# A change to a kernel

A Trainium2 kernel in raw Bass. Each change is traced through the code before it is run; then its result is given, and at the end why.

## The inputs

From the reference program:

~~~python
D_MODEL = 1024
BATCH = 1
SEQ = 1024
DEPTH = 1
CHUNK = 64
Q_BLOCK = 128
EPS = 1e-6
GLA_HEADS = 4
GLA_DK = 64
GLA_DV = 128
GLA_RANK = 16
GLA_TAU = 16.0
SB_HEADS = 8
SB_DH = 64
MEM_LEN = 256
MEM_HEADS = 4
MEM_DH = D_MODEL // MEM_HEADS
PEER_HEADS = 8
PEER_NKEYS = 128
PEER_N = PEER_NKEYS * PEER_NKEYS
PEER_DQ = 256
PEER_TOPK = 16
PEER_TOK_BLOCK = 128
GLA_QK = GLA_HEADS * GLA_DK
GLA_V = GLA_HEADS * GLA_DV
SB_W = SB_HEADS * SB_DH
MIX_W = GLA_V + SB_W
_SPLIT_SIZES = (GLA_QK, GLA_QK, GLA_V, GLA_V, GLA_RANK, SB_W, SB_W, SB_W)
IN_COLS = sum(_SPLIT_SIZES)
kernel_name = "hybrid_gla_stickbreak_peer_block"
_drawn_inputs = setup_inputs
def setup_inputs(seed: int = 0) -> dict:
    key = jax.random.key(seed)
    ks = jax.random.split(key, 24)
    nrm = jax.random.normal
    f32 = jnp.float32
    L, D = DEPTH, D_MODEL
    def gain(k, shape):
        return 1.0 + 0.02 * nrm(k, shape, f32)
    return {
        "x": nrm(ks[0], (BATCH, SEQ, D), f32),
        "mem": nrm(ks[1], (BATCH, MEM_LEN, D), f32),
        "g_mix": gain(ks[2], (L, D)),
        "w_in": nrm(ks[3], (L, D, IN_COLS), f32) * D ** -0.5,
        "w_alpha_up": nrm(ks[4], (L, GLA_RANK, GLA_QK), f32) * GLA_RANK ** -0.5,
        "b_alpha": 0.1 * nrm(ks[5], (L, GLA_QK), f32),
        "g_gla_out": gain(ks[6], (L, GLA_DV)),
        "w_out": nrm(ks[7], (L, MIX_W, D), f32) * MIX_W ** -0.5,
        "g_mem_q": gain(ks[8], (L, D)),
        "g_mem_kv": gain(ks[9], (L, D)),
        "w_mq": nrm(ks[10], (L, D, D), f32) * D ** -0.5,
        "w_mkv": nrm(ks[11], (L, D, 2 * D), f32) * D ** -0.5,
        "w_mo": nrm(ks[12], (L, D, D), f32) * D ** -0.5,
        "g_ffn": gain(ks[13], (L, D)),
        "w_pq": nrm(ks[14], (L, D, PEER_HEADS * PEER_DQ), f32) * D ** -0.5,
        "sub_keys": nrm(ks[15], (L, PEER_HEADS, 2, PEER_NKEYS, PEER_DQ // 2), f32) * (PEER_DQ // 2) ** -0.5,
        "peer_u": nrm(ks[16], (L, PEER_N, D), f32) * D ** -0.5,
        "peer_v": nrm(ks[17], (L, PEER_N, D), f32) * (PEER_HEADS * PEER_TOPK) ** -0.5,
        "g_final": gain(ks[18], (D,)),
    }
def setup_inputs(seed=0):
    import zlib
    import numpy as np
    out = dict(_drawn_inputs(seed))
    spreads = {}
    factors = {'g_mix': 2.894,
     'b_alpha': 3.241,
     'g_gla_out': 6.735,
     'g_mem_q': 8.0,
     'g_mem_kv': 8.0,
     'g_ffn': 64.0,
     'g_final': 8.446}
    for name, (base, spread) in spreads.items():
        noise = np.random.default_rng([zlib.crc32(name.encode()), seed]).standard_normal(out[name].shape)
        drawn = base * np.exp(spread * noise) if base else spread * noise
        out[name] = __import__('jax').numpy.asarray(drawn.astype(out[name].dtype))
    for name, factor in factors.items():
        out[name] = (out[name] * factor).astype(out[name].dtype)
    return out
~~~

## The kernel

This version passes the check below. Parts that the changes do not touch are left out, as marked.

~~~python
from contextlib import ExitStack
import concourse.bass as bass
from concourse import mybir
F32 = mybir.dt.float32
F32R = mybir.dt.float32r
U32 = mybir.dt.uint32
ALU = mybir.AluOpType
ACT = mybir.ActivationFunctionType
AX = mybir.AxisListType.X
ds = bass.ds
P = 128
SEQ = 1024
D = 1024
KT = D // P
NB = SEQ // P
HALF = 512
# ... lines 17 to 24 left out
PH, NKEYS, TOPK = 8, 128, 16
# ... lines 26 to 29 left out
class Chain:
    def __init__(self, eng, sem):
        self.eng, self.sem, self.n = eng, sem, 0
    def __call__(self, ins):
        self.n += 1
        ins.then_inc(self.sem, 1)
        self.eng.wait_ge(self.sem, self.n)
    def restart(self):
        self.eng.sem_clear(self.sem)
        self.n = 0
def wait_alone(co, eng, sem, value):
    eng.wait_ge(sem, value)
    eng.sem_inc(co.steps, 1)
# ... lines 43 to 61 left out
    def sb(self, name, shape, dt=F32, ctx=None):
        return (ctx or self.ctx).enter_context(self.nc.sbuf_tensor(name, shape, dt))
# ... lines 64 to 85 left out
def rstd_steps(link, nc, ms, v, t, y):
    for _ in range(2):
        link(nc.vector.tensor_tensor(t, y, y, ALU.mult))
        link(nc.vector.tensor_tensor(t, t, v, ALU.mult))
        link(nc.vector.tensor_scalar(t, t, -0.5, 1.5, ALU.mult, ALU.add))
        link(nc.vector.tensor_tensor(y, y, t, ALU.mult))
def norm_phase(co, name, tok, nb, gain, feat, rstd, loads=()):
    nc = co.nc
    sem = lambda n: co.sem(f"{name}_{n}")
    landed = [sem(f"landed{i}") for i in range(len(loads))]
    sums_a, var_ready, guess_ready, rstd_ready = sem("sums_a"), sem("var_ready"), sem("guess_ready"), sem("rstd_ready")
    scaled, turned, gained, hi_ready, act_done, done = (sem("scaled"), sem("turned"), sem("gained"), sem("hi_ready"),
                                                        sem("act_done"), sem("done"))
    parted = sem("parted")
    per = nb // max(1, len(loads))
    S = 2
    hi, lo = feat
    with ExitStack() as cx:
        ms = co.sb(f"{name}_ms", [P, nb], ctx=cx)
        var = co.sb(f"{name}_var", [P, nb], ctx=cx)
        tmp = co.sb(f"{name}_tmp", [P, nb], ctx=cx)
# ... lines 107 to 109 left out
        junk = [cx.enter_context(nc.psum_tensor(f"{name}_junk{j}", [P, D], F32)) for j in range(2)]
# ... lines 111 to 177 left out
    def __init__(self, co, name, ctx, n, per, piece, raw_slots=4, U=4):
        self.co, self.n, self.per, self.piece, self.R, self.U = co, n, per, piece, raw_slots, U
        sem = lambda what: co.nc.alloc_semaphore(name=f"{name}_{what}")
        self.landed = [sem(f"landed{j}") for j in range(raw_slots)]
        self.hi_ready, self.ready, self.used = sem("hi_ready"), sem("ready"), sem("used")
        self.raw = co.sb(f"{name}_raw", [P, raw_slots, KT * P], ctx=ctx)
        self.hi = co.sb(f"{name}_hi", [P, 2, KT * P], F32R, ctx=ctx)
        self.lo = co.sb(f"{name}_lo", [P, 2, KT * P], F32R, ctx=ctx)
        self.fetched = False
    def ahead(self):
        self.co.upcoming = self
# ... lines 189 to 198 left out
        U, R, n = self.U, self.R, self.n
# ... lines 200 to 268 left out
def token_gemm_phase(co, name, act_t, nb, w, evac, loads=(), beside=None):
# ... lines 270 to 277 left out
    with ExitStack() as cx:
        banks = [cx.enter_context(nc.psum_tensor(f"{name}_bank{j}", [P, HALF], F32)) for j in range(nb)]
# ... lines 280 to 330 left out
def decay_phase(co, act_t, w_alr, w_up, b_alpha, decay):
# ... lines 332 to 334 left out
    gate_ready, log_ready, reset_ready, done, act_done = (sem("gate_ready"), sem("log_ready"), sem("reset_ready"),
                                                         sem("done"), sem("act_done"))
    split = sem("split")
    with ExitStack() as cx:
# ... lines 339 to 342 left out
        gate = co.sb("decay_gate", [P, 2, SEQ], ctx=cx)
# ... lines 344 to 347 left out
        pr = cx.enter_context(nc.psum_tensor("decay_pr", [P, SEQ], F32))
        pg = cx.enter_context(nc.psum_tensor("decay_pg", [P, 2, SEQ], F32))
# ... lines 350 to 407 left out
def gla_phase(co, feat, tok, decay, act_t, w, out):
    nc = co.nc
    sem = lambda n: co.sem(f"gla_{n}")
    args, exps, operands, values = sem("args"), sem("exps"), sem("operands"), sem("values")
    scores, turned, turned_sb, masked = sem("scores"), sem("turned"), sem("turned_sb"), sem("masked")
    sums, state_ready, o_full, o_free = sem("sums"), sem("state_ready"), sem("o_full"), sem("o_free")
    done, act_done, consts = sem("done"), sem("act_done"), sem("consts")
# ... lines 415 to 418 left out
    with ExitStack() as cx:
# ... lines 420 to 433 left out
        ps = lambda n, shape: cx.enter_context(nc.psum_tensor(n, shape, F32))
# ... lines 435 to 610 left out
def gla_norm_phase(co, heads, tok, ms, gain, mix_t):
    nc = co.nc
    sem = lambda n: co.sem(f"glanorm_{n}")
    var_ready, guess_ready, gate_ready, scaled, turned, done, act_done, loaded, free = (
        sem("var_ready"), sem("guess_ready"), sem("gate_ready"), sem("scaled"), sem("turned"), sem("done"),
        sem("act_done"), sem("loaded"), sem("free"))
    hi_ready = sem("hi_ready")
    R = NB * GLA_HEADS
    with ExitStack() as cx:
        small = co.sb("glanorm_small", [P, 4, R], ctx=cx)
        g = co.sb("glanorm_gain", [P, 1], ctx=cx)
        pt = [cx.enter_context(nc.psum_tensor(f"glanorm_pt{j}", [P, GLA_HEADS, P], F32)) for j in range(2)]
        block = cx.enter_context(nc.Block())
        _, var, tmp, rstd = (small[:, j, :] for j in range(4))
        gate = tok[:, T_OG - 1, :, :]
# ... lines 626 to 632 left out
        def _(dve):
# ... lines 634 to 642 left out
            for b in range(NB):
                dve.wait_ge(gate_ready, b + 1)
                for h in range(GLA_HEADS):
                    oh = heads[:, 0, b, h * GLA_DV:(h + 1) * GLA_DV]
                    last = nc.vector.scalar_tensor_tensor(oh, oh, rstd[:, b * GLA_HEADS + h:b * GLA_HEADS + h + 1],
# ... lines 648 to 654 left out
        def _(pe):
            for b in range(NB):
# ... lines 657 to 659 left out
                for h in range(GLA_HEADS):
                    last = nc.tensor.transpose(pt[b % 2][:, h, :], heads[:, 0, b, h * P:(h + 1) * P], co.ident[:, :])
                last.then_inc(turned, 1)
        @block.scalar
        def _(act):
# ... lines 665 to 672 left out
            for b in range(NB):
                act.wait_ge(turned, b + 1)
                nc.scalar.activation(mix_t[0][:, 0:GLA_HEADS, b * P:(b + 1) * P], pt[b % 2][:, :, :], ACT.Copy,
                                     scale=g[:, 0:1]).then_inc(hi_ready, 1)
    co.end_phase()
def stick_phase(co, feat, tok, spare, mix_t, negtri, negone):
# ... lines 679 to 683 left out
    q_ready, k_ready, v_ready, act_done, hi_ready = sem("q_ready"), sem("k_ready"), sem("v_ready"), sem("act_done"), sem("hi_ready")
# ... lines 685 to 687 left out
    S = 4
    rounds = [[(1, j)] for j in range(2 * QB - 1, QB - 1, -1)] + [[(1, j), (0, j)] for j in range(QB - 1, -1, -1)]
    work = [(h, th, j, max(0, j - QB * th) * P) for r in rounds for th, j in r for h in range(2)]
    before = [max([n for n in range(m) if work[n][:2] == w[:2]], default=m - 2) for m, w in enumerate(work)]
# ... lines 692 to 695 left out
    ended = [w[:2] for w in work if w[2] == 0]
# ... lines 697 to 700 left out
    with ExitStack() as cx:
# ... lines 702 to 710 left out
        pz = [cx.enter_context(nc.psum_tensor(f"stick_pz{j}", [P, HALF], F32)) for j in range(S)]
        po = [[cx.enter_context(nc.psum_tensor(f"stick_po{h}{j}", [P, HALF], F32)) for j in range(NH)] for h in range(2)]
        block = cx.enter_context(nc.Block())
        @block.gpsimd
        def _(pool):
            co.clear_stale(pool)
            pool.sem_inc(carry_ready, C)
            with pool.Fori(0, SB_HEADS // 2) as pr:
# ... lines 719 to 723 left out
                for m in range(N + 2):
                    if m < N:
# ... lines 726 to 730 left out
                        if carries[m]:
# ... lines 732 to 737 left out
                            if c1 < HALF:
                                pool.wait_ge(carry_ready, sum(adds) * pr + (upto(adds, before[m]) + C))
                                ins = pool.tensor_tensor(new[:, c1:], old[:, c1:], sps[:, s, c1:], ALU.add)
# ... lines 741 to 747 left out
        def _(act):
# ... lines 749 to 751 left out
            nc.scalar.activation(tri[:, :], negtri[:, :], ACT.Copy).then_inc(tri_ready, 1)
            def queries(pr):
                nc.scalar.activation(qp[:, :], feat[:, ds(pr, 1), :].rearrange("p o t -> p (o t)"), ACT.Copy,
                                     scale=SB_DH ** -0.5).then_inc(q_ready, 1)
            queries(0)
            with act.Fori(0, SB_HEADS // 2) as pr:
                link.restart()
                for m in range(N + 2):
                    if m < N:
# ... lines 761 to 765 left out
                        nc.scalar.activation(t[:, s, c0:], t[:, s, c0:], ACT.Ln, bias=1.0).then_inc(logs, 1)
# ... lines 767 to 769 left out
                    if m >= 2:
# ... lines 771 to 774 left out
                        nc.scalar.activation(aw[:, s, c0:], pz[s][:, c0:], ACT.Exp).then_inc(a_ready, 1)
        @block.vector
        def _(dve):
            dve.sem_inc(sp_ready, S)
            dve.sem_inc(split, S)
            dve.sem_inc(o_free, 2 * NH)
# ... lines 781 to 784 left out
            with dve.Fori(0, SB_HEADS // 2) as pr:
                for m in range(N + 5):
# ... lines 787 to 789 left out
                    if m < N:
# ... lines 791 to 795 left out
                        nc.vector.scalar_tensor_tensor(sps[:, s, c0:], pz[s][:, c0:], 0.0, t[:, s, c0:],
                                                       ALU.max, ALU.add).then_inc(sp_ready, 1)
# ... lines 798 to 805 left out
                    if 0 <= n < N and last_of[n]:
                        h, th, _, _ = work[n]
                        rows = slice(h * SB_DH, (h + 1) * SB_DH)
                        dve.wait_ge(pv_done, N * pr + (n + 1 + S))
                        hi, lo = (m[rows, ds(GLA_HEADS + pr, 1), th * HALF:(th + 1) * HALF].rearrange("p o t -> p (o t)")
                                  for m in mix_t)
                        nc.vector.tensor_copy(hi, po[h][th][rows, :]).then_inc(hi_ready, 1)
                        dve.wait_ge(hi_ready, 2 * NH * pr + (ended.index((h, th)) + 1))
                        low(nc, lo, po[h][th][rows, :], hi).then_inc(o_free, 1)
        @block.tensor
        def _(pe):
            pe.sem_inc(r_full, S)
            pe.sem_inc(pv_done, S)
            pe.sem_inc(z_full, 1)
            pe.wait_ge(tri_ready, 1)
            with pe.Fori(0, SB_HEADS // 2) as pr:
                wait_alone(co, pe, q_ready, pr + 1)
                wait_alone(co, pe, k_ready, pr + 1)
                for m in range(N + 4):
                    if m < N:
                        h, th, j, c0 = work[m]
                        rows = slice(h * SB_DH, (h + 1) * SB_DH)
                        wait_alone(co, pe, a_ready, N * pr + (m - S + 1 + S))
                        nc.tensor.matmul(pz[m % S][:, c0:], kp[rows, j * P:(j + 1) * P],
                                         qp[rows, th * HALF + c0:(th + 1) * HALF], start=True, stop=False,
                                         skip_group_check=True).then_inc(z_full, 1)
                    n = m - 2
                    if 0 <= n < N:
# ... lines 834 to 838 left out
                        nc.tensor.matmul(pz[s][:, c0:], tri[:, :], sp_lo[:, s, c0:], start=False, stop=False,
                                         skip_group_check=True)
                        last = nc.tensor.matmul(pz[s][:, c0:], tri[:, :], sp_hi[:, s, c0:], start=False,
                                                stop=(c1 == HALF), skip_group_check=True)
                        if c1 < HALF:
                            pe.wait_ge(carry_ready, sum(adds) * pr + (upto(adds, before[n]) + C))
                            last = nc.tensor.matmul(pz[s][:, c1:], negone[:, :], carry[:, h, th, (k + 1) % 2, c1:],
                                                    start=False, stop=True, skip_group_check=True)
                        last.then_inc(r_full, 1)
# ... lines 848 to 850 left out
                    if 0 <= n < N:
                        h, th, j, c0 = work[n]
                        rows = slice(h * SB_DH, (h + 1) * SB_DH)
                        first = j == QB * th + QB - 1
                        if first:
                            wait_alone(co, pe, o_free, 2 * NH * pr + (ended.index((h, th)) + 1))
# ... lines 857 to 860 left out
                        nc.tensor.matmul(po[h][th][rows, c0:], vp[:, j, rows], aw[:, n % S, c0:], start=first,
                                         stop=(j == 0), skip_group_check=True).then_inc(pv_done, 1)
    co.end_phase()
def memory_attention_phase(co, q_t, k_t, v, out_t):
# ... lines 865 to 868 left out
    done = sem("done")
    scale = MEM_DH ** -0.5
    HD = MEM_DH // P
    with ExitStack() as cx:
# ... lines 873 to 876 left out
        ps = [cx.enter_context(nc.psum_tensor(f"mem_ps{j}", [P, MEM_HEADS, MEM], F32)) for j in range(2)]
        pt = cx.enter_context(nc.psum_tensor("mem_pt", [P, MEM_HEADS * MB, P], F32))
        po = cx.enter_context(nc.psum_tensor("mem_po", [P, KT, P], F32))
# ... lines 880 to 890 left out
        def _(act):
            def queries(b, s):
                act.wait_ge(s_full, b + 1)
                nc.scalar.activation(qb[:, s, :, :], q_t[:, :, ds(b * P, P)], ACT.Copy).then_inc(q_ready, 1)
            def exps(b, s):
                act.wait_ge(max_ready, b + 1)
                for h in range(MEM_HEADS):
                    nc.scalar.activation(pr[:, s, h, :], ps[s][:, h, :], ACT.Exp, bias=stat[:, s, 1, h:h + 1],
                                         scale=scale, accum_out=stat[:, s, 2, h:h + 1]).then_inc(probs, 1)
            def body(b, s, more):
                act.wait_ge(turned, b + 1)
                nc.scalar.activation(prt[:, :, :], pt[:, :, :], ACT.Copy).then_inc(turned_sb, 1)
                if more:
                    queries(b + 2, s)
                    exps(b + 2, s)
# ... lines 906 to 911 left out
        def _(pe):
            pe.sem_inc(s_full, 2)
            def attend(b, s):
                pe.wait_ge(q_ready, b + 1)
                for h in range(MEM_HEADS):
                    for k in range(HD):
                        last = nc.tensor.matmul(ps[s][:, h, :], qb[:, s, HD * h + k, :], k_t[:, HD * h + k, :],
                                                start=(k == 0), stop=(k == HD - 1))
                last.then_inc(s_full, 1)
            def body(b, s, more):
                pe.wait_ge(normed, b + 1)
                for h in range(MEM_HEADS):
                    for m in range(MB):
                        last = nc.tensor.transpose(pt[:, MB * h + m, :], pr[:, s, h, m * P:(m + 1) * P], co.ident[:, :])
                last.then_inc(turned, 1)
                if more:
                    attend(b + 2, s)
                pe.wait_ge(turned_sb, b + 1)
                pe.wait_ge(o_taken, b + 1)
                for h in range(MEM_HEADS):
                    for k in range(HD):
                        f = HD * h + k
                        for m in range(MB):
                            last = nc.tensor.matmul(po[:, f, :], v[:, m, f * P:(f + 1) * P], prt[:, MB * h + m, :],
                                                    start=(m == 0), stop=(m == MB - 1))
                last.then_inc(o_full, 1)
# ... lines 938 to 944 left out
        def _(dve):
            link = Chain(dve, done)
            dve.sem_inc(o_taken, 1)
            def maxima(b, s):
# ... lines 949 to 951 left out
                nc.vector.tensor_scalar(neg, mx, -scale, None, ALU.mult).then_inc(max_ready, 1)
            def norms(b, s):
# ... lines 954 to 956 left out
                nc.vector.tensor_tensor(pr[:, s, :, :], pr[:, s, :, :],
                                        inv.unsqueeze(2).broadcast_to([P, MEM_HEADS, MEM]), ALU.mult).then_inc(normed, 1)
            def body(b, s, more):
                link.restart()
                if more:
                    maxima(b + 2, s)
                dve.wait_ge(o_full, b + 1)
                hi, lo = (o[:, :, ds(b * P, P)] for o in out_t)
                link(nc.vector.tensor_copy(hi, po[:, :, :]))
                low(nc, lo, po[:, :, :], hi).then_inc(o_taken, 1)
                if more:
                    norms(b + 2, s)
# ... lines 969 to 973 left out
def key_scores_phase(co, act_t, w, sub_keys, scores):
    nc = co.nc
    sem = lambda n: co.sem(f"keys_{n}")
    NT = 2 * PH
    w.begin()
    U = w.U
    q_full = w.used
    keys_landed, q_sb, s_full, s_taken = (sem(n) for n in ("keys_landed", "q_sb", "s_full", "s_taken"))
    S = 2
    xh, xl = act_t
    with ExitStack() as cx:
        sk = co.sb("keys_sk", [P, NT, P], ctx=cx)
        qt = co.sb("keys_qt", [P, S, SEQ], ctx=cx)
        pq = [cx.enter_context(nc.psum_tensor(f"keys_pq{j}", [P, SEQ], F32)) for j in range(S)]
        pss = [cx.enter_context(nc.psum_tensor(f"keys_ps{j}", [P, NB, P], F32)) for j in range(S)]
        block = cx.enter_context(nc.Block())
# ... lines 990 to 996 left out
        def _(pe):
            pe.sem_inc(s_full, S)
            pe.sem_inc(q_full, S)
            def project(n, j):
                pe.wait_ge(w.ready, n + 1)
                pe.wait_ge(q_sb, n + 1)
                for h in range(SEQ // HALF):
                    cols = slice(h * HALF, (h + 1) * HALF)
                    for k in range(KT):
                        last = product(nc, pq[j % S][:, cols], w.operand(j, slice(k * P, (k + 1) * P)),
                                       (xh[:, k, cols], xl[:, k, cols]), k == 0, k == KT - 1)
                last.then_inc(q_full, 1)
            def products(n, j):
                pe.wait_ge(q_sb, n + (1 + S))
                pe.wait_ge(s_taken, n + 1)
                for b in range(NB):
                    last = nc.tensor.matmul(pss[j % S][:, b, :], qt[:, j % S, b * P:(b + 1) * P],
                                            sk[:, ds(n, 1), :].rearrange("p o c -> p (o c)"), start=True, stop=True)
                last.then_inc(s_full, 1)
            pe.wait_ge(keys_landed, 16)
            ahead(pe, NT, U, project, products)
        def two_ahead(eng, split, take):
            split(0, 0)
            ahead(eng, NT - U, U, lambda n, j: split(n + 1, (j + 1) % U), take)
            split(NT - U + 1, 1)
            for j in range(U):
                if j + 2 < U:
                    split(NT - U + j + 2, j + 2)
                take(NT - U + j, j)
        @block.scalar
        def _(act):
            act.sem_inc(q_sb, S)
            def take(n, j):
                act.wait_ge(q_full, n + (1 + S))
                act.wait_ge(s_full, n + 1)
                nc.scalar.activation(qt[:, j % S, :], pq[j % S][:, :], ACT.Copy).then_inc(q_sb, 1)
            two_ahead(act, lambda n, j: w.highs(act, n, j), take)
        @block.vector
        def _(dve):
            dve.sem_inc(s_taken, S)
            def take(n, j):
                dve.wait_ge(s_full, n + (1 + S))
                nc.vector.tensor_copy(scores[:, :, ds(n, 1), :].rearrange("p b o c -> p (b o) c"),
                                      pss[j % S][:, :, :]).then_inc(s_taken, 1)
            two_ahead(dve, lambda n, j: w.lows(dve, n, j), take)
    co.end_phase()
def expert_phase(co, scores, rstd, uv, g_ffn, g_final, out):
# ... lines 1044 to 1058 stand in the diff
        rows = [ring[:, j, :] for j in range(ROWS)]
# ... lines 1060 to 1098 stand in the diff
            sp.dma_start(gl[:, :], g_final.broadcast_to([P, D])).then_inc(gains_landed, 16)
            sp.sem_inc(stored, 16)
            with sp.Fori(0, NB) as b:
                wait_alone(co, sp, out_ready, b + 1)
                sp.dma_start(out[ds(b, 1)].rearrange("o p d -> p (o d)"), ob[:, :]).then_inc(stored, 16)
                wait_alone(co, sp, stored, 16 * b + 32)
        @block.gpsimd
        def _(pool):
# ... lines 1107 to 1242 stand in the diff
        co = Core(nc, ctx)
        co.steps = ctx.enter_context(nc.semaphore("steps"))
        co.ident = co.sb("ident", [P, P])
        co.H = co.sb("H", [P, NB, D])
        gains = co.sb("gains", [P, 4, KT])
        rstd = co.sb("rstd", [P, NB])
        def halves(name, width, cx):
            return [co.sb(f"{name}_{part}", [P, KT, width], F32R, ctx=cx) for part in ("hi", "lo")]
        mix = ctx.enter_context(ExitStack())
        negtri, negone = co.sb("negtri", [P, P], ctx=mix), co.sb("negone", [P, P], ctx=mix)
        prep = ctx.enter_context(nc.semaphore("prep"))
        gl = ctx.enter_context(nc.semaphore("gl"))
        with nc.Block() as block:
            @block.gpsimd
            def _(pool):
                pool.memset(co.ident[:, :], 0.0).then_inc(prep, 1)
                pool.memset(negone[:, :], -1.0).then_inc(prep, 1)
                pool.memset(negtri[:, :], -1.0).then_inc(prep, 1)
                pool.wait_ge(prep, 3)
                pool.affine_select(out=negtri[:, :], in_=negtri[:, :], compare_op=ALU.is_ge, fill=0.0,
                                   base=0, pattern=[[-1, P]], channel_multiplier=1).then_inc(prep, 1)
                pool.affine_select(out=co.ident[:, :], in_=co.ident[:, :], compare_op=ALU.not_equal, fill=1.0,
                                   base=0, pattern=[[-1, P]], channel_multiplier=1).then_inc(prep, 1)
            @block.sync
            def _(sp):
                sp.dma_start(gains[:, :, :], a['gains'][:, :, :]).then_inc(gl, 16)
                sp.wait_ge(gl, 16)
        xv = a['x'].rearrange("(b p) d -> p b d", p=P)
        loads = [(co.H[:, 2 * j:2 * j + 2, :], xv[:, 2 * j:2 * j + 2, :]) for j in range(4)]
        def pieces(name, n, per, src, cx, **kw):
            return Weights(co, name, cx, n, per, lambda m: src[ds(m, 1)].rearrange("o p c -> p (o c)"), **kw)
        HS = SEQ // HALF
        with mix:
            x_t = halves("x_t", SEQ, mix)
            with ExitStack() as cx:
                heads = co.sb("heads", [P, 1, NB, HALF], ctx=cx)
                def keep(dst):
                    return lambda c, b, bank: nc.vector.tensor_copy(dst[:, ds(c, 1), b, :].rearrange("p o c -> p (o c)"),
                                                                    bank[:, :])
                with ExitStack() as gl:
                    feat = co.sb("feat", [P, F_QS, SEQ], ctx=gl)
                    with ExitStack() as wx:
                        w_values = pieces("values_w", 4, NB, a['w_tok'][0:4], wx).ahead()
                        norm_phase(co, "mixnorm", co.H, NB, gains[:, 0, :], x_t, rstd[:, :], loads=loads)
                        w_feat = pieces("feat_w", F_QS, HS, a['w_feat'][0:F_QS], wx, raw_slots=2).ahead()
                        token_gemm_phase(co, "glavalues", x_t, NB, w_values, keep(heads))
# ... lines 1289 to 1292 left out
                    gla_phase(co, feat, heads, decay, x_t, w_stick, co.H)
                tok = co.sb("tok", [P, NTOK - 1, NB, HALF], ctx=cx)
                with ExitStack() as nrm:
                    sq = co.sb("heads_sq", [P, NB, HALF], ctx=nrm)
                    ms = co.sb("heads_ms", [P, NB * GLA_HEADS], ctx=nrm)
                    def squares(link):
                        o = heads[:, 0, :, :]
                        link(nc.vector.tensor_tensor(sq[:, :, :], o, o, ALU.mult))
                        link(nc.vector.tensor_reduce(ms[:, :], sq[:, :, :].rearrange("p b (h e) -> p (b h) e", e=GLA_DV),
                                                     AX, ALU.add))
                    token_gemm_phase(co, "mixtok", x_t, NB, pieces("tok_w", 4 * (NTOK - 1), NB, a['w_tok'][4:4 * NTOK], nrm),
                                     keep(tok), beside=squares)
                    gla_norm_phase(co, heads, tok, ms[:, :], a['g_gla'], x_t)
                stick_phase(co, co.H, tok, heads[:, 0, :, :], x_t, negtri, negone)
            def add(c, b, bank):
                h = co.H[:, b, ds(c * HALF, HALF)]
                return nc.vector.tensor_tensor(h, h, bank[:, :], ALU.add)
# ... lines 1310 to 1386 left out
~~~

## The check

Each version is built for the chip and then run in the instruction-level simulator with its race detector on. The run must end, and the outputs must be finite and agree with the reference within bounds. A version can fail by a data race, a semaphore race, a deadlock, NaN or inf, wrong values, a read of memory that it has not written, or a refusal by the build. The simulator fills memory that was never written with NaN and refuses most reads of bytes that still belong to an earlier tile.

## Change 1, to the kernel above

~~~diff
--- before.py
+++ after.py
@@ -1044,15 +1044,17 @@
     nc = co.nc
     sem = lambda n: co.sem(f"expert_{n}")
     G = NB * PH
-    ROWS = PB = 8
+    ROWS = 8
     DG = 4
+    Q = 4
+    AHEAD = 2
     E = 2 * D
     landed = [sem(f"landed{j}") for j in range(ROWS)]
     (gains_landed, iota_ready, s_ready, best_ready, exp_ready, index_ready, gate_ready, dots, diag_ready, row_used,
-     acc_taken, var_ready, guess_ready, out_ready, stored, done, act_done, dot_done) = (
+     acc_taken, var_ready, guess_ready, out_ready, stored, done, act_done, end_done) = (
         sem(n) for n in ("gains_landed", "iota_ready", "s_ready", "best_ready", "exp_ready", "index_ready", "gate_ready",
                          "dots", "diag_ready", "row_used", "acc_taken", "var_ready", "guess_ready", "out_ready",
-                         "stored", "done", "act_done", "dot_done"))
+                         "stored", "done", "act_done", "end_done"))
     with ExitStack() as cx:
         sb = lambda n, shape, dt=F32: co.sb(f"expert_{n}", shape, dt, ctx=cx)
         ring = sb("rows", [P, ROWS, E])
@@ -1060,39 +1062,35 @@
         gf, gl = sb("gffn", [P, D]), sb("gfinal", [P, D])
         xn, hb, ob = sb("xn", [P, D]), sb("hb", [P, D]), sb("ob", [P, D])
         s_in = sb("s_in", [P, 2, 2, NKEYS])
-        s_rest = sb("s_rest", [P, NKEYS])
+        s_rest = sb("s_rest", [P, 2, NKEYS])
         top = sb("top", [P, 2, TOPK])
         top_i = sb("top_i", [P, 2, TOPK], U32)
         top_f = sb("top_f", [P, 2, TOPK])
         cand = sb("cand", [P, TOPK, TOPK])
         cand_rest = sb("cand_rest", [P, TOPK, TOPK])
-        best = sb("best", [P, 2, TOPK])
+        best = sb("best", [P, Q, TOPK])
         best_j = sb("best_j", [P, TOPK], U32)
         pos = sb("pos", [P, 2, TOPK], U32)
         pos_f = sb("pos_f", [P, 2, TOPK])
         iota = sb("iota", [P, TOPK])
         hot = sb("hot", [P, 2, TOPK, TOPK])
         picked = sb("picked", [P, 2, TOPK])
-        index = sb("index", [P, 2, TOPK], U32)
-        gate = sb("gate", [P, 2, TOPK])
-        small = sb("small", [P, 6])
+        index = sb("index", [P, Q, TOPK], U32)
+        gate = sb("gate", [P, Q, TOPK])
+        small = sb("small", [P, 3, Q])
         small2 = sb("small2", [P, 4])
         dot = sb("dot", [P, 2, TOPK])
         wt = sb("wt", [P, 2, 2, TOPK])
         dg = sb("dg", [P, DG, P])
         acc = cx.enter_context(nc.psum_tensor("expert_acc", [P, D], F32))
-        junk = cx.enter_context(nc.psum_tensor("expert_junk", [P, D], F32))
+        junk = [cx.enter_context(nc.psum_tensor(f"expert_junk{j}", [P, D], F32)) for j in range(2)]
         block = cx.enter_context(nc.Block())
         groups = scores.rearrange("p b (h c) n -> p (b h) (c n)", c=2)
-        def over_groups(eng, group, before=None, after=None):
-            with eng.Fori(0, NB) as b:
-                if before:
-                    before(b)
-                with eng.Fori(0, PH // 2) as i:
-                    for s in range(2):
-                        group(PH * b + 2 * i + s, s)
-                if after:
-                    after(b)
+        def over_blocks(eng, body):
+            body(0, False, False)
+            with eng.Fori(1, NB - 1) as b:
+                body(b, True, False)
+            body(NB - 1, True, True)
         @block.sync
         def _(sp):
             sp.dma_start(gf[:, :], g_ffn.broadcast_to([P, D])).then_inc(gains_landed, 16)
@@ -1107,136 +1105,232 @@
             co.clear_stale(pool)
             pool.iota(iota[:, :], pattern=[[1, TOPK]], base=0, channel_multiplier=0,
                       allow_small_or_imprecise_dtypes=True).then_inc(iota_ready, 1)
-            def group(g, s):
+            def group(g, q):
                 wait_alone(co, pool, index_ready, g + 1)
                 for r in range(TOPK):
                     wait_alone(co, pool, row_used, TOPK * g + r + 1)
                     pool.indirect_dma_start(
                         out=rows[r % ROWS], out_offset=None, in_=uv,
-                        in_offset=bass.IndirectOffsetOnAxis(ap=index[:, s, r:r + 1], axis=0),
+                        in_offset=bass.IndirectOffsetOnAxis(ap=index[:, q, r:r + 1], axis=0),
                         bounds_check=NKEYS * NKEYS - 1, oob_is_err=False).then_inc(landed[r % ROWS], 16)
-            over_groups(pool, group)
+            def body(b, more, last):
+                for h in range(PH):
+                    group(PH * b + h, h % Q)
+            over_blocks(pool, body)
         @block.vector
         def _(dve):
-            link = Chain(dve, done)
             LOWEST = -3.0e38
-            def top16(value, index_out, values, rest, flat=lambda x: x):
-                for e in range(2):
-                    part = slice(8 * e, 8 * e + 8)
-                    src = values if e == 0 else rest
-                    link(nc.vector.max(value[:, part], src))
-                    link(nc.vector.max_index(index_out[:, part], value[:, part], src))
-                    if e == 0:
-                        link(nc.vector.match_replace(rest, value[:, part], src, LOWEST))
-            def select(g, s):
-                link.restart()
+            count = [0]
+            def put(ins):
+                count[0] += 1
+                ins.then_inc(done, 1)
+                return count[0]
+            def have(n):
+                dve.wait_ge(done, n)
+            def restart():
+                have(count[0])
+                dve.sem_clear(done)
+                count[0] = 0
+            flat = lambda x: x[:, :, :].rearrange("p a b -> p (a b)")
+            def select(g, q, i2):
+                S = [s_in[:, i2, c, :] for c in range(2)]
+                R = [s_rest[:, c, :] for c in range(2)]
+                lo, hi = slice(0, 8), slice(8, 16)
                 wait_alone(co, dve, s_ready, g + 1)
+                m = [put(nc.vector.max(top[:, c, lo], S[c])) for c in range(2)]
+                yield
                 for c in range(2):
-                    top16(top[:, c, :], top_i[:, c, :], s_in[:, s, c, :], s_rest[:, :])
-                link(nc.vector.tensor_copy(top_f[:, :, :], top_i[:, :, :]))
-                link(nc.vector.tensor_tensor(cand[:, :, :], top[:, 0, :].unsqueeze(2).broadcast_to([P, TOPK, TOPK]),
-                                             top[:, 1, :].unsqueeze(1).broadcast_to([P, TOPK, TOPK]), ALU.add))
-                flat = lambda x: x[:, :, :].rearrange("p a b -> p (a b)")
-                top16(best[:, s, :], best_j[:, :], flat(cand), flat(cand_rest))
-                link(nc.vector.tensor_scalar(small[:, s:s + 1], best[:, s, 0:1], -1.0, None, ALU.mult))
+                    have(m[c])
+                    put(nc.vector.max_index(top_i[:, c, lo], top[:, c, lo], S[c]))
+                yield
+                r = [put(nc.vector.match_replace(R[c], top[:, c, lo], S[c], LOWEST)) for c in range(2)]
+                yield
+                for c in range(2):
+                    have(r[c])
+                    m[c] = put(nc.vector.max(top[:, c, hi], R[c]))
+                yield
+                for c in range(2):
+                    have(m[c])
+                    i = put(nc.vector.max_index(top_i[:, c, hi], top[:, c, hi], R[c]))
+                yield
+                n = put(nc.vector.tensor_tensor(cand[:, :, :], top[:, 0, :].unsqueeze(2).broadcast_to([P, TOPK, TOPK]),
+                                                top[:, 1, :].unsqueeze(1).broadcast_to([P, TOPK, TOPK]), ALU.add))
+                have(i)
+                put(nc.vector.tensor_copy(top_f[:, :, :], top_i[:, :, :]))
+                yield
+                have(n)
+                n = put(nc.vector.max(best[:, q, lo], flat(cand)))
+                yield
+                have(n)
+                put(nc.vector.max_index(best_j[:, lo], best[:, q, lo], flat(cand)))
+                n = put(nc.vector.match_replace(flat(cand_rest), best[:, q, lo], flat(cand), LOWEST))
+                yield
+                have(n)
+                n = put(nc.vector.max(best[:, q, hi], flat(cand_rest)))
+                put(nc.vector.tensor_scalar(small[:, 0, q:q + 1], best[:, q, 0:1], -1.0, None, ALU.mult))
+                yield
+                have(n)
+                n = put(nc.vector.max_index(best_j[:, hi], best[:, q, hi], flat(cand_rest)))
+                yield
+                have(n)
                 dve.sem_inc(best_ready, 1)
-                link(nc.vector.tensor_scalar(pos[:, 0, :], best_j[:, :], 4, None, ALU.logical_shift_right))
-                link(nc.vector.tensor_scalar(pos[:, 1, :], best_j[:, :], TOPK - 1, None, ALU.bitwise_and))
-                link(nc.vector.tensor_copy(pos_f[:, :, :], pos[:, :, :]))
+                put(nc.vector.tensor_scalar(pos[:, 0, :], best_j[:, :], 4, None, ALU.logical_shift_right))
+                n = put(nc.vector.tensor_scalar(pos[:, 1, :], best_j[:, :], TOPK - 1, None, ALU.bitwise_and))
+                yield
+                have(n)
+                n = put(nc.vector.tensor_copy(pos_f[:, :, :], pos[:, :, :]))
+                yield
+                have(n)
                 for c in range(2):
-                    link(nc.vector.tensor_tensor(hot[:, c, :, :], pos_f[:, c, :].unsqueeze(2).broadcast_to([P, TOPK, TOPK]),
-                                                 iota[:, :].unsqueeze(1).broadcast_to([P, TOPK, TOPK]), ALU.is_equal))
-                    link(nc.vector.tensor_tensor(hot[:, c, :, :], hot[:, c, :, :],
-                                                 top_f[:, c, :].unsqueeze(1).broadcast_to([P, TOPK, TOPK]), ALU.mult))
-                link(nc.vector.tensor_reduce(picked[:, :, :], hot[:, :, :, :], AX, ALU.add))
-                link(nc.vector.scalar_tensor_tensor(index[:, s, :], picked[:, 0, :], float(NKEYS), picked[:, 1, :],
-                                                    ALU.mult, ALU.add))
+                    n = put(nc.vector.tensor_tensor(hot[:, c, :, :],
+                                                    pos_f[:, c, :].unsqueeze(2).broadcast_to([P, TOPK, TOPK]),
+                                                    iota[:, :].unsqueeze(1).broadcast_to([P, TOPK, TOPK]), ALU.is_equal))
+                yield
+                for c in range(2):
+                    have(n - 1 + c)
+                    m[c] = put(nc.vector.tensor_tensor(hot[:, c, :, :], hot[:, c, :, :],
+                                                       top_f[:, c, :].unsqueeze(1).broadcast_to([P, TOPK, TOPK]), ALU.mult))
+                yield
+                have(m[1])
+                n = put(nc.vector.tensor_reduce(picked[:, :, :], hot[:, :, :, :], AX, ALU.add))
+                have(n)
+                n = put(nc.vector.scalar_tensor_tensor(index[:, q, :], picked[:, 0, :], float(NKEYS), picked[:, 1, :],
+                                                       ALU.mult, ALU.add))
+                yield
+                have(n)
                 dve.sem_inc(index_ready, 1)
-                dve.wait_ge(exp_ready, g + 1)
-                link(nc.vector.reciprocal(small[:, 4 + s:5 + s], small[:, 2 + s:3 + s]))
-                link(nc.vector.tensor_scalar(gate[:, s, :], best[:, s, :], small[:, 4 + s:5 + s], None, ALU.mult))
-                dve.sem_inc(gate_ready, 1)
-            def group(g, s):
-                select(g + 1, 1 - s)
-                for r in range(TOPK):
-                    dve.wait_ge(landed[r % ROWS], 16 * (TOPK // ROWS * g + r // ROWS + 1))
-                    link(nc.vector.tensor_tensor_reduce(junk[:, :], rows[r % ROWS][:, 0:D], xn[:, :], 1.0, 0.0,
-                                                        ALU.mult, ALU.add, dot[:, s, r:r + 1]))
-                    dve.sem_inc(dots, 1)
-            def before(b):
-                link.restart()
-                dve.wait_ge(gains_landed, 32)
-                link(nc.vector.scalar_tensor_tensor(xn[:, :], co.H[:, ds(b, 1), :].rearrange("p o d -> p (o d)"),
-                                                    rstd[:, ds(b, 1)], gf[:, :], ALU.mult, ALU.mult))
-            def after(b):
-                link.restart()
+                wait_alone(co, dve, exp_ready, g + 1)
+                n = put(nc.vector.reciprocal(small[:, 2, q:q + 1], small[:, 1, q:q + 1]))
+                have(n)
+                nc.vector.tensor_scalar(gate[:, q, :], best[:, q, :], small[:, 2, q:q + 1], None, ALU.mult)\
+                    .then_inc(gate_ready, 1)
+                yield
+            def finish(b):
+                ms, var, tmp, y = (small2[:, j:j + 1] for j in range(4))
                 dve.wait_ge(row_used, TOPK * PH * (b + 1) + ROWS)
-                link(nc.vector.tensor_copy(hb[:, :], acc[:, :]))
-                dve.sem_inc(acc_taken, 1)
-                ms, var, tmp, y = (small2[:, j:j + 1] for j in range(4))
-                link(nc.vector.tensor_tensor_reduce(junk[:, :], hb[:, :], hb[:, :], 1.0, 0.0, ALU.mult, ALU.add, ms))
+                nc.vector.tensor_copy(hb[:, :], acc[:, :]).then_inc(acc_taken, 1)
+                yield
+                yield
+                dve.wait_ge(acc_taken, b + 1)
+                dve.wait_ge(stored, 16 * (b + 1))
+                n = put(nc.vector.tensor_tensor_reduce(ob[:, :], hb[:, :], hb[:, :], 1.0, 0.0, ALU.mult, ALU.add, ms))
+                yield
+                have(n)
                 nc.vector.tensor_scalar(var, ms, 1.0 / D, EPS, ALU.mult, ALU.add).then_inc(var_ready, 1)
+                yield
+                yield
+                yield
                 dve.wait_ge(guess_ready, b + 1)
-                rstd_steps(link, nc, ms, var, tmp, y)
-                dve.wait_ge(stored, 16 * b + 16)
+                for _ in range(2):
+                    n = put(nc.vector.tensor_tensor(tmp, y, y, ALU.mult))
+                    have(n)
+                    n = put(nc.vector.tensor_tensor(tmp, tmp, var, ALU.mult))
+                    have(n)
+                    yield
+                    n = put(nc.vector.tensor_scalar(tmp, tmp, -0.5, 1.5, ALU.mult, ALU.add))
+                    have(n)
+                    n = put(nc.vector.tensor_tensor(y, y, tmp, ALU.mult))
+                    have(n)
+                    yield
                 nc.vector.scalar_tensor_tensor(ob[:, :], hb[:, :], y, gl[:, :], ALU.mult, ALU.mult).then_inc(out_ready, 1)
-            dve.sem_inc(acc_taken, 1)
+                yield
+            def body(b, more, last):
+                have(count[0])
+                if more:
+                    dve.wait_ge(dots, TOPK * PH * b)
+                else:
+                    dve.wait_ge(gains_landed, 32)
+                n = put(nc.vector.scalar_tensor_tensor(xn[:, :], co.H[:, ds(b, 1), :].rearrange("p o d -> p (o d)"),
+                                                       rstd[:, ds(b, 1)], gf[:, :], ALU.mult, ALU.mult))
+                have(n)
+                for h in range(PH):
+                    g = PH * b + h
+                    restart()
+                    chosen = None if last and h >= PH - AHEAD else select(g + AHEAD, (h + AHEAD) % Q, h % 2)
+                    ended = None
+                    for r in range(TOPK):
+                        if more or h or r >= 2:
+                            wait_alone(co, dve, dots, TOPK * g + (r - 1))
+                        dve.wait_ge(landed[r % ROWS], 16 * (TOPK // ROWS * g + r // ROWS + 1))
+                        nc.vector.tensor_tensor_reduce(junk[r % 2][:, :], rows[r % ROWS][:, 0:D], xn[:, :], 1.0, 0.0,
+                                                       ALU.mult, ALU.add, dot[:, h % 2, r:r + 1]).then_inc(dots, 1)
+                        if chosen:
+                            next(chosen)
+                        if more and h == 0:
+                            if r == 1:
+                                ended = finish(b - 1)
+                            elif r > 1:
+                                next(ended, None)
             dve.wait_ge(iota_ready, 1)
-            select(0, 0)
-            over_groups(dve, group, before, after)
+            for g in range(AHEAD):
+                for _ in select(g, g, g):
+                    pass
+                restart()
+            over_blocks(dve, body)
+            for _ in finish(NB - 1):
+                pass
         @block.scalar
         def _(act):
             link = Chain(act, act_done)
             def scores_in(g, s):
                 nc.scalar.activation(s_in[:, s, :, :].rearrange("p c n -> p (c n)"),
-                                     groups[:, ds(g % G, 1), :].rearrange("p o n -> p (o n)"), ACT.Copy).then_inc(s_ready, 1)
-            def exps(g, s):
+                                     groups[:, ds(g, 1), :].rearrange("p o n -> p (o n)"), ACT.Copy).then_inc(s_ready, 1)
+            def exps(g, q):
                 act.wait_ge(best_ready, g + 1)
-                link(nc.scalar.activation(best[:, s, :], best[:, s, :], ACT.Exp, bias=small[:, s:s + 1],
-                                          accum_out=small[:, 2 + s:3 + s]))
-                act.sem_inc(exp_ready, 1)
-            def group(g, s):
-                link.restart()
-                act.wait_ge(index_ready, g + 1)
-                scores_in(g + 2, s)
-                exps(g + 1, 1 - s)
-                act.wait_ge(gate_ready, g + 1)
-                for r in range(TOPK):
-                    act.wait_ge(dots, TOPK * g + r + 1)
-                    link(nc.scalar.activation(wt[:, s, 0, r:r + 1], dot[:, s, r:r + 1], ACT.Gelu))
-                    link(nc.scalar.activation(wt[:, s, 1, r:r + 1], wt[:, s, 0, r:r + 1], ACT.Copy,
-                                              scale=gate[:, s, r:r + 1]))
-                    act.wait_ge(row_used, TOPK * g + r + 1 + ROWS - DG)
-                    nc.scalar.activation(dg[:, r % DG, :], co.ident[:, :], ACT.Copy,
-                                         scale=wt[:, s, 1, r:r + 1]).then_inc(diag_ready, 1)
-            def after(b):
+                nc.scalar.activation(best[:, q, :], best[:, q, :], ACT.Exp, bias=small[:, 0, q:q + 1],
+                                     accum_out=small[:, 1, q:q + 1]).then_inc(exp_ready, 1)
+            def finish(b):
                 act.preload_act_table_set(LN_EXP)
-                link.restart()
                 act.wait_ge(var_ready, b + 1)
                 link(nc.scalar.activation(small2[:, 2:3], small2[:, 1:2], ACT.Ln))
                 nc.scalar.activation(small2[:, 3:4], small2[:, 2:3], ACT.Exp, scale=-0.5).then_inc(guess_ready, 1)
+            def body(b, more, last):
+                for h in range(PH):
+                    g, q, s = PH * b + h, h % Q, h % 2
+                    link.restart()
+                    act.wait_ge(gate_ready, g + 1)
+                    for r in range(TOPK):
+                        if r == 2 and not (last and h >= PH - AHEAD - 1):
+                            act.wait_ge(index_ready, g + AHEAD)
+                            scores_in(g + AHEAD + 1, (h + AHEAD + 1) % 2)
+                        if r == 12 and not (last and h >= PH - AHEAD):
+                            exps(g + AHEAD, (h + AHEAD) % Q)
+                        if r == 7 and h == 0 and more:
+                            finish(b - 1)
+                        act.wait_ge(dots, TOPK * g + r + 1)
+                        link(nc.scalar.activation(wt[:, s, 0, r:r + 1], dot[:, s, r:r + 1], ACT.Gelu))
+                        link(nc.scalar.activation(wt[:, s, 1, r:r + 1], wt[:, s, 0, r:r + 1], ACT.Copy,
+                                                  scale=gate[:, q, r:r + 1]))
+                        act.wait_ge(row_used, TOPK * g + r + 1 + ROWS - DG)
+                        nc.scalar.activation(dg[:, r % DG, :], co.ident[:, :], ACT.Copy,
+                                             scale=wt[:, s, 1, r:r + 1]).then_inc(diag_ready, 1)
             scores_in(0, 0)
             scores_in(1, 1)
             exps(0, 0)
-            over_groups(act, group, None, after)
+            act.wait_ge(index_ready, 1)
+            scores_in(2, 0)
+            exps(1, 1)
+            over_blocks(act, body)
+            finish(NB - 1)
         @block.tensor
         def _(pe):
             pe.sem_inc(row_used, ROWS)
-            def before(b):
-                pe.wait_ge(acc_taken, b + 1)
+            def body(b, more, last):
+                if more:
+                    pe.wait_ge(acc_taken, b)
                 for h in range(2):
                     nc.tensor.matmul(acc[:, h * HALF:(h + 1) * HALF], co.ident[:, :],
                                      co.H[:, ds(b, 1), h * HALF:(h + 1) * HALF].rearrange("p o d -> p (o d)"),
                                      start=True, stop=False, skip_group_check=True)
-            def group(g, s):
-                for r in range(TOPK):
-                    pe.wait_ge(diag_ready, TOPK * g + r + 1)
-                    for h in range(2):
-                        last = nc.tensor.matmul(acc[:, h * HALF:(h + 1) * HALF], dg[:, r % DG, :],
-                                                rows[r % ROWS][:, D + h * HALF:D + (h + 1) * HALF],
-                                                start=False, stop=False, skip_group_check=True)
-                    last.then_inc(row_used, 1)
-            over_groups(pe, group, before)
+                for g in range(PH):
+                    for r in range(TOPK):
+                        pe.wait_ge(diag_ready, TOPK * PH * b + (TOPK * g + r + 1))
+                        for h in range(2):
+                            last_mm = nc.tensor.matmul(acc[:, h * HALF:(h + 1) * HALF], dg[:, r % DG, :],
+                                                       rows[r % ROWS][:, D + h * HALF:D + (h + 1) * HALF],
+                                                       start=False, stop=False, skip_group_check=True)
+                        last_mm.then_inc(row_used, 1)
+            over_blocks(pe, body)
     co.end_phase()
 def program(nc, a, out):
     with ExitStack() as ctx:
~~~

### Trace

1. Hunks in order.
 - Constants: ROWS=8, Q=4, AHEAD=2; `dot_done` becomes `end_done`, so the semaphore count is unchanged.
 - Buffers: `s_rest` gets 2 slots; `best`, `index`, `gate` get 4; `small` becomes [P,3,Q]; `junk` becomes two PSUM tensors.
 - `over_groups` becomes `over_blocks`: body(0), Fori(1, 7), body(7).
 - Pool: slot q = h % 4.
 - DVE: `select` and `finish` are generators stepped between row dot products; `put`/`have` replace links; `dots` and `gate_ready` are incremented by the instructions.
 - ACT: scores three groups ahead, exps two ahead, `finish(b - 1)` at r==7 of h==0.
 - PE: `acc_taken` is waited at b, only when `more`.

2. Space. PSUM: `acc` takes 2 banks and each `junk` 2, so 6 of 8. SBUF growth is 512 + 3·128 + 24 = 920 bytes per partition. The printed large items are H 32 KiB, ring 64 KiB, five [P,D] 20 KiB, and scores 8·16·128·4 = 64 KiB: 180 KiB, plus about 10 KiB of small ones, against about 208 KiB. The full total cannot be formed from the printed lines, but the growth is small.

3. Does `next(chosen)` ever run out, or leave work undone? The yields in `select` follow: max lo (1), index lo (2), replace (3), max hi (4), index hi (5), cand/top_f (6), best lo (7), best_j lo and cand_rest (8), best hi and small (9), best_j hi (10), pos (11), pos_f (12), equality (13), mult (14), reduce/index (15), gate (16). Sixteen steps meet TOPK = 16 calls. The match is exact and nothing follows the last yield. `finish` has 1,2,3, then 4,5,6, then 7 to 10, then 11; calls at r=2..15 number 14, and `next(ended, None)` tolerates the end.

4. Data dependences inside `select`. Match_replace reads `top` lo after `have(m[c])` in step 2. Max hi waits `r[c]`, index hi waits `m[c]`. Cand reads all of `top`, whose hi writers were waited in step 5. `top_f` has `have(i)`. Best lo has cand's n. `small` reads best lo, waited in step 8. `pos` waits best_j hi, a later put than best_j lo on a strict FIFO engine. Can an interleaved `finish` put disturb `have(n - 1 + c)`? The two equality puts sit in one step with no yield between them, so n-1 and n are theirs. Reduce waits m[1], index waits reduce, `index_ready` comes after `have(n)`, and gate after the reciprocal.

5. Is the Python `count` right round the Fori edge? `have(count[0])` at body(1) is traced with the count left by h=7 of body(0): one select, no finish. The loop body also ends with h=7 and one select, so the same number holds on each trip. xn adds one, then `restart()` waits that and clears. In body(7), h=6 clears h=5's count and h=7 clears a zero. `done` is waited only on DVE, so no other engine can meet the clear. The gate instruction, outside `done`, signals `gate_ready`.

6. `s_in` slots. Prologue: scores 0 and 1 into slots 0 and 1; after `index_ready` 1, scores 2 into slot 0. Group g at r==2 waits `index_ready` ≥ g+2, so select(g+1) has finished with slot (g+1)%2, which equals (g+3)%2. Select(g+2) reads slot h%2. Last block: scores stop after h=4 (group 63), exps after h=5 (group 63), selects after h=5. In the middle loop the greatest index is 8·6+7+3 = 58, in range. These counts agree.

7. Four-slot buffers. At group g, DVE rewrites slot (g+2)%4, last used by group g-2. `index`: every DMA of g-2 was waited through `landed`. `gate`: at r=15 `landed` implies `row_used` ≥ 16g+16, hence PE through row 16g+7, hence ACT past g-2. `best`: ACT's in-place exp follows `best_ready`, which follows `have` on the last best_j; DVE reads it after `exp_ready`. `dot[:, h % 2, r]` at g needs ACT past row r of g-2; `landed` proves rows through 16g+r-8, later than 16g-32+r.

8. `junk[r % 2]`: the wait `dots` ≥ 16g+r-1 covers row r-2, the same tensor. At g=0 rows 0 and 1 use different ones; at h=1, r=0 the value 15 covers row 14. Completion increments also make `dot` visible before ACT's wait. xn's rewrite waits `dots` ≥ 128b, every product of earlier blocks.

9. Block edge, b=1. DVE at h=0, r=2: rows 128..130 need `row_used` ≥ 131, old rows only. `finish(0)` waits 128+8 = 136, all of block 0. The copy of `acc` gives `acc_taken` = 1 and PE's start matmul waits 1. ACT at r=4 needs row 128 used, which PE can supply after that copy. At r==7 ACT waits `var_ready` 1, issued by DVE at r=5; DVE waits `guess_ready` at r=8. DVE's landed wait at r=8 needs row 128 used, already possible. No cycle. PE and DVE stay ordered on the `acc` banks, both directions waited.

10. Can exps deadlock? DVE waits `exp_ready` g+3 at r=15; ACT issues that exp before r=12's product, needing `best_ready` g+3 (DVE r=10) and `row_used` for its row 11, that is rows through 7. ACT needs nothing of r=15. DVE's `s_ready` g+3 at r=0 was supplied by ACT in group g-1 at r==2, or by the prologue. Open waits all point backwards.

11. `ob` as sum-of-squares scratch: for finish(b), `stored` ≥ 16(b+1) is the initial 16 plus b stores, so every earlier store has drained. The final write follows `have` on that sum. `small2` slots 2 and 3 are rewritten by ACT only after `var_ready`, itself after the previous finish. `hb` is read by DVE before its next copy, with many completed `dots` waits between.

12. Operands: the added forms are the old instructions on other slices; `junk` stays an fp32 PSUM output, `ob` is SBUF fp32. ACT mixes Ln/Exp/Gelu; the Trainium skill (ScalarE: Activation LUTs) says the back end puts a load before each activation that needs one. ACT's `link.restart()` per group keeps its count static, and the h=0 finish adds its link inside the group. The expression `b - 1` on a loop register is new in this phase; no printed line shows its refusal.

13. Weighing. No fault was met. The riskiest new access is `finish(b - 1)` copying `acc` while the next block runs, closed by `row_used` ≥ 128b+8 on one side and `pe.wait_ge(acc_taken, b)` on the other. The remaining risk is a builder rule or a detector's view of partially waited `done` counts. The forecast is a pass.

Verdict before the run: it passes the check (chance of passing: 82 in 100).

### Result

The version passed the check. It also gave the right result on a Trainium2 chip.

## Why change 1 passed

A near version failed with a data race:

~~~text
RaceCondition: Single-core race (core 0)
WRITE(expert_junk1) without proper synchronization with prior op WRITE(expert_junk1) which is DVE instruction #957, but this WRITE is only synchronized with DVE instructions through #956.
Prior Instruction I-9943 : DVE TENSOR_TENSOR_REDUCE wait:S[expert_landed1]>=16 out=[dt.float32@expert_junk1_set:[[1024, 128], [1, 1024]], dt.float32@expert_dot_set+1:[[32, 128], [1, 1]]] in=[dt.float32@expert_rows_set+2048:[[16384, 128], [1, 1024]], dt.float32@expert_xn_set:[[1024, 128], [1, 1024]], 0, 1] isa_opcode=174 verify=True op_name=TENSOR_TENSOR_REDUCE rd1_en=True subdim=0 shape=CustomDveShape.TTSS imm2=0.0 row=1 perf_max=0 stateful=False 
[cut]
~~~

From that version to this one:

~~~diff
--- before.py
+++ after.py
@@ -1212,5 +1212,6 @@
                 yield
                 yield
-                dve.wait_ge(acc_taken, b + 2)
+                dve.wait_ge(acc_taken, b + 1)
+                dve.wait_ge(stored, 16 * (b + 1))
                 n = put(nc.vector.tensor_tensor_reduce(ob[:, :], hb[:, :], hb[:, :], 1.0, 0.0, ALU.mult, ALU.add, ms))
                 yield
@@ -1249,4 +1250,6 @@
                     ended = None
                     for r in range(TOPK):
+                        if more or h or r >= 2:
+                            wait_alone(co, dve, dots, TOPK * g + (r - 1))
                         dve.wait_ge(landed[r % ROWS], 16 * (TOPK // ROWS * g + r // ROWS + 1))
                         nc.vector.tensor_tensor_reduce(junk[r % 2][:, :], rows[r % ROWS][:, 0:D], xn[:, :], 1.0, 0.0,
@@ -1256,5 +1259,4 @@
                         if more and h == 0:
                             if r == 1:
-                                dve.wait_ge(stored, 16 * b)
                                 ended = finish(b - 1)
                             elif r > 1:
~~~

The easiest break is the scratch output `junk[r % 2]`. The old kernel wrapped every row product in `link(...)`, so each had completed before the next. Here the products increment only `dots`, and `have(n)` waits only on `done`. Before row 3, the last such wait in `select` is for the two `max` puts issued ahead of row 1's product, so nothing there covers that product. The protection is `wait_alone(co, dve, dots, TOPK * g + (r - 1))`: at g=0, r=3 it asks for 2, so rows 0 and 1 are complete before `junk[1]` is rewritten.

The near version lacks that wait. Its message names the earlier write as DVE instruction #957, waiting `S[expert_landed1]>=16`, reading `expert_rows_set+2048` and writing `expert_dot_set+1`: row 1 of an even group, by the code g=0. Synchronization reached only #956. The later write is cut off; likely it is row 3.

The deciding rule comes from the message: two writes to the same bytes of one buffer on DVE need a completion wait or an explicit drain between them. The Trainium skill (VectorE: DVE Perf Modes) says that the DRAIN does not make a same-engine read-after-write safe; for two writes it gives no such measurement.

By the code, the near version's `acc_taken` wait of `b + 2` exceeds the `b + 1` increments available, a likely hang (not run). Its last `finish` also lacked a `stored` wait.

The trace in hindsight. Step 8 decided it: it named the reused `junk` tensor and its wait, with row r-2 covered and the value 15 at h=1, r=0 covering row 14. Recounted, these hold, as do the 16 yields of `select`, the 920 bytes, the threshold 136 and last group 63.



Step 13 ranked the `acc` copy as riskiest, while the near run failed at the access closed in step 8. The result settles its doubt about partially waited `done` counts, and step 12's about `b - 1` on a loop register. Step 2 left the full SBUF total open because lines are left out; the build settles that it fits.

To carry over. When per-instruction waits on one engine are thinned out and two scratch outputs alternate, find for each reuse the wait (on the increment of the earlier writer or of a later compute instruction on that engine) or the explicit drain, and check that it covers the write two steps back.
